# A change to a kernel

A Trainium2 kernel in raw Bass. Each change is traced through the code before it is run; then its result is given, and at the end why.

## The inputs

From the reference program:

~~~python
D_MODEL = 1024
BATCH = 1
SEQ = 512
DEPTH = 2
HEAD_DIM = 64
N_HEADS = D_MODEL // HEAD_DIM
A_KV_HEADS = 4
CMP_BLOCK = 32
CMP_STRIDE = 16
CMP_HIDDEN = 256
SEL_BLOCK = 64
N_SELECT = 16
WINDOW_A = 512
QUERY_BLOCK = 128
B_KV_HEADS = 2
WINDOW_B = 128
N_A_LAYERS = max(1, DEPTH // 2)
D_FF = 2816
CONV_WIDTH = 3
ROPE_THETA = 10000.0
EPS = 1e-6
NEG = -1e30
FORCE = 1e6
A_SPLIT = [N_HEADS * HEAD_DIM] + [A_KV_HEADS * HEAD_DIM] * 6 + [3 * N_HEADS]
A_IN_COLS = sum(A_SPLIT)
N_EVEN = (DEPTH + 1) // 2
N_ODD = DEPTH // 2
BLOCK = 128
A_HEADS = 8
A_KV_HEADS_2 = 2
A_GROUP = A_HEADS // A_KV_HEADS_2
A_HEAD_DIM = D_MODEL // 16
A_WINDOW = 128
A_WIDTH = A_HEADS * A_HEAD_DIM
A_KV_WIDTH = A_KV_HEADS_2 * A_HEAD_DIM
B_WIDTH = D_MODEL // 2
POOL_WINDOWS = (2, 4, 8, 16)
B_GROUPS = len(POOL_WINDOWS)
B_GROUP_DIM = B_WIDTH // B_GROUPS
EVEN_IN = A_WIDTH + 2 * A_KV_WIDTH + B_WIDTH
C_HEADS = 8
C_NOPE = 64
C_ROPE = 32
C_VDIM = 64
C_Q_RANK = D_MODEL // 4
D_BLOCKS = 8
def setup_inputs(seed=0):
    out = dict(first_inputs(seed))
    for name, value in second_inputs(seed + 1).items():
        if name != "x":
            out[name + "_2"] = value
    return out
def setup_inputs(seed=0):
    import zlib
    import numpy as np
    out = dict(_drawn_inputs(seed))
    spreads = {}
    factors = {'norm_attn': 5.98,
     'kv_norm': 8.0,
     'b_sinks': 13.401,
     'e_norm_mix_2': 4.47,
     'e_sink_2': 8.0,
     'e_pool_scale_2': 4.854,
     'o_norm_mix_2': 10.96,
     'o_g_cq_2': 42.315,
     'o_g_ckv_2': 47.186,
     'o_conv_b_2': 23.68,
     'o_lru_ba_2': 200.0,
     'o_lru_bx_2': 64.0,
     'final_norm_2': 23.195,
     'norm_mlp_2': 7.159}
    for name, (base, spread) in spreads.items():
        noise = np.random.default_rng([zlib.crc32(name.encode()), seed]).standard_normal(out[name].shape)
        drawn = base * np.exp(spread * noise) if base else spread * noise
        out[name] = jnp.asarray(drawn.astype(out[name].dtype))
    for name, factor in factors.items():
        out[name] = (out[name] * factor).astype(out[name].dtype)
    return out
~~~

## The kernel

This version passes the check below. Parts that the changes do not touch are left out, as marked.

~~~python
from contextlib import ExitStack
import numpy as np
import concourse.bass as bass
from concourse import mybir
F32 = mybir.dt.float32
F32R = mybir.dt.float32r
BF16 = mybir.dt.bfloat16
ALU = mybir.AluOpType
ACT = mybir.ActivationFunctionType
AX_X = mybir.AxisListType.X
P = 128
SEQ = 512
QT = SEQ // P
DM = 1024
KD = DM // P
HD = 64
EPS = 1e-6
NEG = -1e30
NEG_FIRST = 3e38
THETA = 10000.0
UNIT = 16 * P
LINE = 64
LEAD = LINE // 4
NSA_HEADS, NSA_GROUPS = 16, 4
CMP_STRIDE, CMP_BLOCK, CMP_HIDDEN = 16, 32, 256
CMP_N = SEQ // CMP_STRIDE
HALF_TOK = SEQ // 2
CMP_WIN = CMP_N - 1
FFN_TILES = 2816 // P
MLP_TILES = 4096 // P
MLA_HEADS, MLA_NOPE, MLA_ROPE = 8, 64, 32
MLA_QK = MLA_NOPE + MLA_ROPE
LRU_TILES = 4
LRU_C = 8.0
POOL_WINDOWS = (2, 4, 8, 16)
POOL_PAD = 8
POOL_LEN = SEQ + 2 * POOL_PAD
CHUNK = 8
LAYERS = ("nsa", "ffn", "swa", "ffn", "even", "mlp", "odd", "mlp")
PHASES = {
    "nsa": (("cmp_in", 2), ("k", 2), ("cmp_w1", 4), ("q", 3), ("gate", 1), ("q_last", 1), ("v", 2), ("out", 4)),
    "swa": (("q", 3), ("kv", 1), ("q_last", 1), ("out", 4)),
    "even": (("u", 2), ("kv", 1), ("q", 1), ("pool", 1), ("q_last", 1), ("out", 4)),
    "odd": (("xr", 2), ("cq", 1), ("gates0", 1), ("ckv", 1), ("xg0", 1), ("gates1", 1), ("xg1", 1), ("uq", 1),
            ("ukv", 1), ("out", 4)),
    "ffn": (("in0", 16), ("out0", 4), ("in2", 6), ("out1", 4), ("out2", 4)),
    "mlp": (("in0", 8), ("out0", 4), ("in2", 4), ("out1", 4), ("in3", 4), ("out2", 4), ("out3", 4)),
}
OUTER = {
    "ffn": {"out0": (8, 0, 8), "out1": (8, CHUNK, 16), "out2": (6, 0, 22)},
    "mlp": {"out0": (8, 0, 4), "out1": (8, CHUNK, 8), "out2": (8, 0, 12), "out3": (8, CHUNK, 16)},
}
INNER = {
    "ffn": {"in0": (0, 0), "in2": (0, 16)},
    "mlp": {"in0": (0, 0), "in2": (0, 8), "in3": (CHUNK, 12)},
}
LAST_PHASE = {"nsa": "out", "swa": "out", "even": "out", "odd": "out", "ffn": "out2", "mlp": "out3"}
# ... lines 58 to 63 stand in the diff
def totals(layers, amount):
    out, n = [], 0
    for kind in layers:
        out.append(n)
        n += amount.get(kind, 0)
    return out + [n]
def unit_plan(layers):
    first, n = [], 0
    for kind in layers:
        at = {}
        for name, count in PHASES[kind]:
            at[name] = n
            n += count
        first.append(at)
    return first, n
def vector_columns():
    at, n = {}, 0
    for name, cols in (
        ("norm_attn0", 8), ("norm_attn1", 8), ("norm_ffn0", 8), ("norm_ffn1", 8), ("kv_norm", 8),
        ("e_norm", 8), ("o_norm", 8), ("norm_mlp0", 8), ("norm_mlp1", 8), ("final1", 8), ("final", 8),
        ("pool_scale", 4), ("g_cq", 2), ("g_ckv", 1), ("conv_w", 16), ("conv_b", 4),
        ("lru_ba", 8), ("lru_bx", 8), ("lru_lam", 8),
        ("ffn_w0", 132), ("ffn_b0", 44), ("ffn_w1", 132), ("ffn_b1", 44), ("cmp_pos", 32), ("eps", 1), ("eps2", 1), ("fold", 8),
    ):
        at[name] = n
        n += cols
    return at, -(-n // LEAD) * LEAD
VEC, VEC_N = vector_columns()
class Steps:
    def __init__(self):
        self.n, self.term, self.stack = 0, 0, []
    def tick(self):
        self.n += 1
        return self.n + self.term
    def enter(self, i, per):
        self.stack.append((self.n, self.term, per))
        self.term = self.term + i * per
    def leave(self, times):
        n, self.term, per = self.stack.pop()
        assert self.n - n == per, (self.n - n, per)
        self.n = n + times * per
def rows_of(head):
    return slice(HD * (head % 2), HD * (head % 2) + HD)
def span(t, n=1):
    return slice(t * P, (t + n) * P)
def build_program(nc, d, layers=LAYERS):
    first, n_units = unit_plan(layers)
    L_END = len(layers)
    with ExitStack() as ctx:
# ... lines 113 to 163 left out
        QUERY = {"nsa": mids["q_all"], "swa": mids["q_all"], "even": mids["q_even"]}
# ... lines 165 to 217 left out
        c_max, c_sum, c_inv = (sb(f"c_{x}", [P, 2, 16]) for x in ("max", "sum", "inv"))
# ... lines 219 to 227 left out
        row_sum = sb("row_sum", [P, 8])
        inv_sum = sb("inv_sum", [P, 8])
# ... lines 230 to 232 left out
        D = ctx.enter_context(nc.psum_tensor("D", [P, 4, SEQ], F32))
# ... lines 234 to 252 left out
        d_free = [sem("d_free0"), sem("d_free1")]
# ... lines 254 to 287 left out
        sink_in = sem("sink_in")
        scored = sem("scored")
        maxed = sem("maxed")
        exped = sem("exped")
        normed = sem("normed")
        inverted = sem("inverted")
# ... lines 294 to 307 left out
        c_normed = sem("c_normed")
# ... lines 309 to 355 left out
        units_before = totals(layers, {k: t * QT * BRANCHES[k] for k, t in TILES.items()})
        tiles_before = totals(layers, TILES)
        qpairs_before = totals(layers, {"nsa": 4, "swa": 4, "even": 2})
        late_before = totals(layers, {"nsa": 0, "swa": 1, "even": 1})
        krope_before = totals(layers, {"nsa": 2, "swa": 1, "even": 1})
        v_before = totals(layers, {"swa": 1, "even": 1})
        sinks_before = totals(layers, {k: TILES[k] * QT for k in SINK0})
        tables_before = totals(layers, {k: 1 for k in ROTARY})
        NAMES = {"nsa": ["norm_attn0"], "swa": ["norm_attn1"], "even": ["e_norm"], "odd": ["o_norm"],
                 "ffn": ["norm_ffn0", "norm_ffn1"], "mlp": ["norm_mlp0", "norm_mlp1"]}
        nth = [layers[:l].count(kind) for l, kind in enumerate(layers)]
        GAIN = [VEC[NAMES[kind][nth[l]]] for l, kind in enumerate(layers)] + [VEC["final"]]
        def two_norms(norm):
            return 0 < norm < L_END and layers[norm] == "even"
# ... lines 370 to 383 left out
        def attention_units(kind):
            return [(t, qt, branch) for t in range(TILES[kind]) for qt in range(QT)
                    for branch in range(BRANCHES[kind])]
        def key_blocks(kind, qt):
            first_block = {"nsa": 0, "swa": max(qt - 1, 0), "even": max(qt - 1, 0), "odd": 0}[kind]
            last_block = {"nsa": qt, "swa": qt, "even": min(qt + 1, QT - 1), "odd": QT - 1}[kind]
            return list(range(first_block, last_block + 1))
        def edge_masks(kind, qt):
            blocks = key_blocks(kind, qt)
            if kind == "nsa":
                return masks[:, 5 - len(blocks):5, :]
            if kind == "swa":
# ... lines 396 to 398 left out
            return masks[:, 3:5, :] if blocks[0] == qt else masks[:, 0:2, :]
        def probs(kind, a):
            return prob[:, a % 2] if kind == "odd" else prob_4[:, a % 4]
        def pair_of(a):
            return 2 * (a % 4)
        def query_of(kind, t, o, qt):
            if kind == "odd":
                return mla_qn[rows_of(o), t, span(qt)]
            return QUERY[kind][rows_of(o), t, span(qt)]
        def keys_of(kind, t, o, qt, branch):
            blocks = key_blocks(kind, qt)
            cols = span(blocks[0], len(blocks))
            if kind == "nsa":
                return kdup[rows_of(o), t // 2, branch, cols]
            if kind == "odd":
                return mla_kn[rows_of(o), t, cols]
            return kd2[rows_of(o), t // (TILES[kind] // 2), cols]
        def values_of(kind, t, o, block, branch):
            if kind == "nsa":
                return vall[:, block, branch, t // 2, :]
            if kind == "odd":
# ... lines 420 to 423 left out
        def gate_of(t, o, qt, branch):
            c = 3 * (2 * t + o) + 1 + branch
            return gates[:, qt, c:c + 1]
# ... lines 427 to 456 left out
        def _(pe):
# ... lines 458 to 518 left out
            def feed_forward(l, kind, at):
                for name, count in PHASES[kind]:
                    u0 = at[name]
                    if name in INNER[kind]:
# ... lines 523 to 528 left out
                        with pe.Fori(0, (count - done) // 2) as i:
                            for j in range(2):
                                project(u0 + done + j, x_norm, i=i)
                    else:
                        ks, slot, units = OUTER[kind][name]
                        pe.wait_ge(mid_low, inner_before[l] + units)
# ... lines 535 to 542 left out
            def scores(kind, unit, a):
                t, qt, branch = unit
                par, w = a % 2, len(key_blocks(kind, qt))
                alone = kind != "odd"
                for o in range(2):
                    last = nc.tensor.matmul(X[:, 2 * par + o, 0:w * P], query_of(kind, t, o, qt),
                                            keys_of(kind, t, o, qt, branch), start=True, stop=alone,
                                            skip_group_check=not alone)
                if kind == "odd":
                    for o in range(2):
                        rows = rotary_rows(t, o)
                        last = nc.tensor.matmul(X[:, 2 * par + o, :], mla_qr[rows, t // 2, span(qt)], mla_kr[rows, :],
                                                start=False, stop=True, skip_group_check=True)
                last.then_inc(scored, 1)
            def turn(kind, unit, a):
                for o in range(2):
                    for j in range(len(key_blocks(kind, unit[1]))):
                        last = nc.tensor.transpose(D[:, o, span(j)], probs(kind, a)[:, o, span(j)], ident[:, :])
                last.then_inc(turned, 1)
            def times_values(kind, unit, a, end):
                t, qt, branch = unit
                blocks = key_blocks(kind, qt)
                for j, b in enumerate(blocks):
                    for o in range(2):
                        last = nc.tensor.matmul(D[rows_of(o), 2 + t % 2, span(qt)], values_of(kind, t, o, b, branch),
                                                prob_t[:, a % 2, o, span(j)],
                                                start=kind != "nsa" and j == 0,
                                                stop=end if kind == "nsa" else j == len(blocks) - 1,
                                                skip_group_check=True)
                last.then_inc(pv_done, 1)
            def compressed_scores(l, g):
                pe.wait_ge(q_ready, qpairs_before[l] + g + 1)
                if g == 0:
                    pe.wait_ge(gate_ready, 1)
                    pe.wait_ge(cmp_z, 2)
                else:
                    pe.wait_ge(c_shifted, g)
                for side in range(2):
                    nc.tensor.matmul(X[:, 2 + side, 0:HALF_TOK], ident_b[:, :],
                                     mask_c[:, side * HALF_TOK:(side + 1) * HALF_TOK], start=True, stop=True)
                for qt in range(QT):
                    for n in range(2):
                        c = (2 * qt + n) * CMP_N
                        for side in range(2):
                            last = nc.tensor.matmul(X[:, 2 + side, c:c + CMP_N],
                                                    QUERY["nsa"][rows_of(side), 2 * g + n, span(qt)],
                                                    kc_all[rows_of(side), g, :], start=False, stop=True,
                                                    skip_group_check=True)
                last.then_inc(c_scored, 1)
            def compressed_turn(g, out):
                pe.wait_ge(c_normed, g + 1)
                for qt in range(QT):
                    last = nc.tensor.transpose(out[:, span(qt)], c_prob[:, g % 2, span(qt)], ident[:, :])
                last.then_inc(c_turned, 1)
            def compressed_values(t):
                for o in range(2):
                    r = slice(64 * o + CMP_N * (t % 2), 64 * o + CMP_N * (t % 2) + CMP_N)
                    nc.tensor.matmul(D[rows_of(o), 2 + t % 2, :], vc_all[r, t // 2, :], c_prob_t[r, t // 2, :],
                                     start=True, stop=False, skip_group_check=True)
            def attend(kind, l, u=None):
                units, a0 = attention_units(kind), units_before[l]
                count, per = len(units), QT * BRANCHES[kind]
                lag = LAG[kind]
                for s in range(count + lag + 1):
                    if s < count:
                        if kind == "swa" and units[s] == (6, 0, 0) or kind == "even" and units[s] == (2, 0, 0):
                            pe.wait_ge(q_ready, qpairs_before[l + 1])
                        if s >= 2 and kind == "odd":
                            pe.wait_ge(exped, a0 + s - 1)
                        elif s >= 2:
                            pe.wait_ge(maxed, a0 + s - 1)
                        scores(kind, units[s], a0 + s)
                    if s == 1 and kind in SINK0:
                        last_swap(u)
                    if kind == "nsa" and s in (3, 6):
                        g = s // 3 + 1
                        if g == 3:
                            pe.wait_ge(c_evac, 3)
                        compressed_turn(g, D[:, 3, :])
                    if 0 <= s - lag < count:
                        n = s - lag
                        pe.wait_ge(normed, a0 + n + 1)
                        if kind != "odd":
                            pe.wait_ge(second_normed, a0 + n + 1)
                        if n >= 1:
                            pe.wait_ge(evac, a0 + n)
                        elif kind == "nsa":
                            for v in range(u, u + 2):
                                pe.wait_ge(d_free[v % 2], v // 2 + 1)
                        elif kind in SINK0:
                            pe.wait_ge(q_half, late_before[l] + 1)
                        turn(kind, units[n], a0 + n)
                    if 0 <= s - lag - 1 < count:
                        n = s - lag - 1
                        t = n // per
                        if n % per == 0:
                            if t >= 2:
                                pe.wait_ge(ao_low, tiles_before[l] + t - 1)
                            if kind == "nsa":
                                pe.wait_ge(c_evac, 4 if t % 2 else t // 2 + 1)
                                compressed_values(t)
                        pe.wait_ge(evac, a0 + n + 1)
                        times_values(kind, units[n], a0 + n, n % per == per - 1)
            def swap(u, out):
                pe.wait_ge(d_free[u % 2], u // 2 + 1)
                for j in range(2):
                    last = nc.tensor.matmul(out[:, j, :], perm[:, :], zq[:, j, :], start=True, stop=True)
                last.then_inc(q_rot, 1)
            def query_swap(u, pair):
                return lambda: swap(u, X[:, 2 * pair:2 * pair + 2, :])
            def last_swap(u):
                swap(u, D[:, 2 * (u % 2):2 * (u % 2) + 2, :])
            def attention_ends(kind, l):
                pe.wait_ge(ao_low, tiles_before[l] + TILES[kind])
            def out_product(l, at):
                with pe.Fori(0, 2) as i:
                    for j in range(2):
                        project(at["out"] + j, x_mid(0), i=i)
            def key_swap(u, pair):
                pe.wait_ge(d_free[u % 2], u // 2 + 1)
                nc.tensor.matmul(X[:, 2 * pair, :], perm[:, :], kz2[:, :], start=True, stop=True).then_inc(k_rot, 1)
                for t in range(QT):
                    last = nc.tensor.transpose(X[:, 2 * pair + 1, span(t)], vz2[:, span(t)], ident[:, :])
                last.then_inc(v_turned, 1)
            def nsa_values(l, u):
                for z in range(2):
                    unit_arrives(u + z)
                    for k in range(4):
                        for t in range(QT):
# ... lines 672 to 776 left out
            def swa(l, at):
# ... lines 778 to 788 left out
                attend("swa", l, at["q_last"])
                attention_ends("swa", l)
                out_product(l, at)
            def even(l, at):
# ... lines 793 to 810 left out
                attend("even", l, at["q_last"])
                attention_ends("even", l)
# ... lines 813 to 827 left out
            def odd(l, at):
# ... lines 829 to 889 left out
                attend("odd", l)
                pe.wait_ge(yd_low, 4)
                attention_ends("odd", l)
                out_product(l, at)
            programs = {"nsa": nsa, "swa": swa, "even": even, "odd": odd}
# ... lines 895 to 903 left out
        def _(act):
# ... lines 905 to 924 left out
            def gain_high(l, t):
                if layers[l] == "swa":
# ... lines 927 to 1013 left out
            def feed_forward(l, kind, at):
                for name, count in PHASES[kind]:
                    u0 = at[name]
                    if name in INNER[kind]:
                        slot, before = INNER[kind][name]
                        def unit(k, i=0):
                            if kind == "ffn":
                                if not isinstance(i, int) or k + 2 <= count:
                                    split_high(u0 + k + 2, i)
                                ffn_unit(l, u0 + k, conv_before[l] + before + k, slot + k, before + k, i)
                            else:
                                split_high(u0 + k + 1, i)
                                mlp_unit(u0 + k, inner_before[l] + before + k, slot + 2 * k, i)
                        done, tail = 0, 0
                        if kind == "ffn":
                            tail = 2
                            if name != "in0":
                                split_high(u0 + 1)
                        if name == "in0":
                            split_high(u0 + 1)
                            rstd_copy(l)
                            if kind == "ffn":
                                unit(0)
                            else:
                                mlp_unit(u0, inner_before[l], slot)
                            unit(1)
                            done = 2
                        times = (count - done - tail) // 2
                        with act.Fori(0, times) as i:
                            steps.enter(i, 0 if kind == "ffn" else 2)
                            for j in range(2):
                                unit(done + j, i)
                            steps.leave(times)
                        for k in range(count - tail, count):
                            unit(k)
                    elif name != LAST_PHASE[kind]:
                        with act.Fori(0, 2) as i:
                            for j in range(2):
                                split_high(u0 + j + 1, i)
                last_phase(l)
            def compressed_copy(g, turned_in):
                act.wait_ge(c_turned, g + 1)
                copy(c_prob_t[:, g, :], turned_in).then_inc(c_evac, 1)
            def attend(kind, l, u_out):
                units, a0 = attention_units(kind), units_before[l]
                count, per = len(units), QT * BRANCHES[kind]
                lag = LAG[kind]
                for s in range(count + lag + 2):
                    if kind == "nsa" and s in (4, 7):
                        compressed_copy(s // 3 + 1, D[:, 3, :])
                    if 0 <= s - lag < count:
                        a = a0 + s - lag
                        w = len(key_blocks(kind, units[s - lag][1])) * P
                        act.wait_ge(turned, a + 1)
# ... lines 1068 to 1080 stand in the diff
                            x = X[:, 2 * (a % 2) + o, 0:w] if kind == "odd" else p[:, o, 0:w]
                            ins = nc.scalar.activation(p[:, o, 0:w], x, ACT.Exp, bias=neg_max[:, c + o:c + o + 1],
                                                       scale=1.0 if kind == "odd" else -1.0,
                                                       accum_out=row_sum[:, c + o:c + o + 1])
                        ins.then_inc(exped, 1)
                    if s >= lag + 2 and (s - lag - 2) % per == per - 1:
                        t = (s - lag - 2) // per
                        act.wait_ge(pv_done, a0 + s - lag - 1)
                        copy(mid[:, t, 0, :], D[:, 2 + t % 2, :]).then_inc(ao_high, 1)
                    if kind == "odd" and s in (4, 8, 9):
                        for t in {4: (0,), 8: (1,), 9: (2, 3)}[s]:
                            act.wait_ge(yd_done, t + 1)
                            copy(mid[:, 4 + t, 0, :], lru_x[:, t, :]).then_inc(yd_high, 1)
                    if HIGH_STEP <= s < HIGH_STEP + 8:
                        high_piece(u_out + (s - HIGH_STEP) // 4, (s - HIGH_STEP) % 4)
            def queries_out(l, u, n):
                used(u)
                if n >= 1:
                    act.wait_ge(q_ready, qpairs_before[l] + n)
                s = u % 2
                copy(zq[:, :, :], D[:, 2 * s:2 * s + 2, :]).then_inc(d_free[s], 1)
            def key_value(u):
                used(u)
                s = u % 2
                copy(kz2[:, :], D[:, 2 * s, :])
                copy(vz2[:, :], D[:, 2 * s + 1, :]).then_inc(d_free[s], 1)
            def values_out(l, bank):
                act.wait_ge(v_turned, v_before[l] + 1)
                for t in range(QT):
                    ins = copy(va2[:, t, :, :], X[:, bank, span(t)].rearrange("p (g e) -> p g e", g=2),
                               scale=rstd_t[:, t:t + 1])
                ins.then_inc(v_ready, 1)
            def load_exp():
                nc.scalar.activation(warm[:, :], vec[:, VEC["eps"]:VEC["eps"] + 1], ACT.Exp)
            def nsa(l, at):
                load_tables(l)
                u = at["cmp_in"]
                parts = pos_x[:, 0:64].rearrange("p (n h j) -> p n h j", h=2, j=2)
                copy(parts[:, :, 0, :], vec[:, VEC["cmp_pos"]:VEC["cmp_pos"] + 32]
                     .rearrange("p (n j) -> p n j", j=2)).then_inc(cmp_high, 1)
                split_high(u + 1)
                rstd_copy(l)
                split_high(at["k"])
                for kv in range(2):
                    act.wait_ge(d_free[(u + kv) % 2], (u + kv) // 2 + 1)
                    copy(cmp_x[:, kv, 0], cmp_f[:, kv]).then_inc(cmp_high, 1)
                    if kv == 0:
                        split_high(at["k"] + 1)
# ... lines 1129 to 1193 left out
            def swa(l, at):
# ... lines 1195 to 1208 left out
                attend("swa", l, at["out"])
                last_phase(l)
            def even(l, at):
# ... lines 1212 to 1233 left out
                attend("even", l, at["out"])
                last_phase(l)
            def odd(l, at):
# ... lines 1237 to 1353 left out
                attend("odd", l, at["out"])
# ... lines 1355 to 1364 left out
            programs = {"nsa": nsa, "swa": swa, "even": even, "odd": odd}
# ... lines 1366 to 1375 left out
        def _(dve):
# ... lines 1377 to 1399 left out
            def gain_low(l, t):
                dve.wait_ge(xg_high, 4 * splits_before[l] + 1 + t)
                if layers[l] == "swa":
# ... lines 1403 to 1412 left out
            def rstd(norm):
                if two_norms(norm):
# ... lines 1415 to 1420 left out
                    nc.vector.reciprocal(block_rstd[:, :], two_rms[:, 0:QT])
                    nc.vector.reciprocal(rstd_t[:, :], two_rms[:, QT:]).then_inc(rstd_done, 1)
                    return
                dve.wait_ge(rms_done, norm + 1)
                nc.vector.reciprocal(rstd_t[:, :], rms_t[:, :]).then_inc(rstd_done, 1)
# ... lines 1426 to 1524 left out
            def feed_forward(l, kind, at):
                if kind == "ffn":
                    nc.vector.memset(conv_in[:, :, :, LEAD - 2:LEAD], 0.0)
                for name, count in PHASES[kind]:
                    u0 = at[name]
                    if name in INNER[kind]:
                        _, before = INNER[kind][name]
                        def unit(k, i=0, split=True):
                            if split and kind != "ffn":
                                split_low(u0 + k + 1, i)
                            if kind == "ffn":
                                ffn_unit(l, u0 + k, conv_before[l] + before + k, inner_before[l] + before + k,
                                         before + k, not isinstance(i, int) or k + 2 <= count, i)
# ... lines 1538 to 1551 left out
                        times = (count - done - tail) // 2
# ... lines 1553 to 1557 left out
                        for k in range(count - tail, count):
# ... lines 1559 to 1570 left out
            def recurrence_inputs(t):
                for n in range(2 * t, 2 * t + 2):
                    b = lru_ri[:, n % 4, 1, :]
                    dve.wait_ge(lru_root, n + 1)
                    ins = nc.vector.tensor_tensor(b, b, lru_ri[:, n % 4, 0, :], ALU.mult)
                link(ins)
            def recurrence(n):
                out, a, b = lru_ri[:, n % 4, 0, :], decay(n), lru_ri[:, n % 4, 1, :]
                if n % 2:
                    out, a, b = out[:, ::-1], a[:, ::-1], b[:, ::-1]
                nc.vector.tensor_tensor_scan(out, a, b, 0.0, ALU.mult, ALU.add).then_inc(lru_used, 1)
            def both_ways(t):
                m = 2 * t % 4
                dve.wait_ge(lru_used, 2 * t + 2)
                nc.vector.tensor_tensor(lru_x[:, t, :], lru_ri[:, m, 0, :], lru_ri[:, m + 1, 0, :],
                                        ALU.add).then_inc(lru_sum, 1)
            def gated(t):
                dve.wait_ge(lru_sum, t + 1)
                dve.wait_ge(gelu_done, t // 2 + 1)
                nc.vector.tensor_tensor(lru_x[:, t, :], lru_x[:, t, :], lru_g[:, t, :], ALU.mult).then_inc(yd_done, 1)
            def gated_low(t):
                dve.wait_ge(yd_high, t + 1)
                low(mid[:, 4 + t, 1, :], lru_x[:, t, :], mid[:, 4 + t, 0, :]).then_inc(yd_low, 1)
            def recurrence_step(s):
                if s == 0:
                    recurrence_inputs(2)
                if s == 1:
                    recurrence(4)
                if s == 2:
                    recurrence(5)
                if s == 3:
                    both_ways(2)
                    gated(0)
                if s == 4:
                    recurrence_inputs(3)
                if s == 5:
                    recurrence(6)
                if s == 6:
                    recurrence(7)
                if s == 7:
                    both_ways(3)
                    gated(1)
                if s == 8:
                    gated(2)
                    gated(3)
                if s == 9:
                    gated_low(0)
                    gated_low(1)
# ... lines 1619 to 1624 stand in the diff
                lag = LAG[kind]
                for s in range(count + lag + 2):
                    if kind in SINK0 and s in (2, 4, 5):
                        late_rotary(kind, l, n_late, u_late, (2, 4, 5).index(s))
                    if kind == "nsa" and s in (2, 4):
                        compressed_norm(s // 2 + 1)
                    if s < count:
                        a = a0 + s
                        b, c, w = 2 * (a % 2), pair_of(a), len(key_blocks(kind, units[s][1])) * P
                        dve.wait_ge(scored, a + 1)
                        if kind == "odd":
                            ins = nc.vector.tensor_reduce(neg_max[:, c:c + 2], X[:, b:b + 2, 0:w], AX_X, ALU.max,
                                                          negate=True)
                        else:
                            if s >= 4:
                                dve.wait_ge(turned, a - 3)
                            for o in range(2):
                                least = NEG_FIRST
                                if kind in SINK0:
                                    head = SINK0[kind] + 2 * units[s][0] + o
                                    least = sinks[:, head:head + 1]
                                blocks = "p (m k) -> p m k"
                                ins = nc.vector.tensor_tensor_reduce(
                                    probs(kind, a)[:, o, 0:w].rearrange(blocks, k=P),
# ... lines 1649 to 1669 stand in the diff
                        low(mid[:, t, 1, :], D[:, 2 + t % 2, :], mid[:, t, 0, :]).then_inc(ao_low, 1)
                    if kind == "odd":
                        recurrence_step(s)
                    if LOW_STEP <= s < LOW_STEP + 8:
                        low_piece(u_out + (s - LOW_STEP) // 4, (s - LOW_STEP) % 4)
            def query_rotary(kind, l, n, pair):
                two, scale = [P, 2, SEQ], HD ** -0.5
                dve.wait_ge(q_rot, qpairs_before[l] + n + 1)
                nc.vector.scalar_tensor_tensor(zq[:, :, :], zq[:, :, :], scale, cos[:, :].unsqueeze(1).to_broadcast(two),
                                               ALU.mult, ALU.mult)
                link(nc.vector.scalar_tensor_tensor(rope_t[:, :, :], X[:, 2 * pair:2 * pair + 2, :], scale,
                                                    sin[:, :].unsqueeze(1).to_broadcast(two), ALU.mult, ALU.mult))
                nc.vector.tensor_tensor(QUERY[kind][:, 2 * n:2 * n + 2, :], zq[:, :, :], rope_t[:, :, :],
                                        ALU.add).then_inc(q_ready, 1)
                dve.wait_ge(q_ready, qpairs_before[l] + n + 1)
            def late_rotary(kind, l, n, u, part):
                two, scale = [P, 2, SEQ], HD ** -0.5
                if part == 0:
                    dve.wait_ge(q_rot, qpairs_before[l] + n + 1)
                    nc.vector.scalar_tensor_tensor(rope_t[:, :, :], D[:, 2 * (u % 2):2 * (u % 2) + 2, :], scale,
                                                   sin[:, :].unsqueeze(1).to_broadcast(two), ALU.mult,
                                                   ALU.mult).then_inc(q_half, 1)
                elif part == 1:
                    link(nc.vector.scalar_tensor_tensor(zq[:, :, :], zq[:, :, :], scale,
                                                        cos[:, :].unsqueeze(1).to_broadcast(two), ALU.mult, ALU.mult))
                else:
                    dve.wait_ge(q_half, late_before[l] + 1)
                    nc.vector.tensor_tensor(QUERY[kind][:, 2 * n:2 * n + 2, :], zq[:, :, :], rope_t[:, :, :],
                                            ALU.add).then_inc(q_ready, 1)
            def compressed_max(g):
                buf = g % 2
                view = X[:, 2:4, 0:HALF_TOK].rearrange("p s (n c) -> p s n c", c=CMP_N)
                top = c_max[:, buf].rearrange("p (s n) -> p s n", s=2)
                dve.wait_ge(c_scored, g + 1)
                link(nc.vector.tensor_reduce(top, view, AX_X, ALU.max))
                shifted = c_shift[:, buf].rearrange("p (t s n c) -> p s t n c", t=QT, s=2, c=CMP_N)
                for side in range(2):
                    ins = nc.vector.tensor_tensor(
                        shifted[:, side], view[:, side].rearrange("p (t n) c -> p t n c", t=QT),
                        top[:, side].rearrange("p (t n) -> p t n", t=QT).unsqueeze(3).to_broadcast([P, QT, 2, CMP_N]),
                        ALU.subtract)
                ins.then_inc(c_shifted, 1)
            def compressed_norm(g):
                buf = g % 2
                prob_c = c_prob[:, buf].rearrange("p (n c) -> p n c", c=CMP_N)
                dve.wait_ge(c_exped, g + 1)
                link(nc.vector.tensor_reduce(c_sum[:, buf], prob_c, AX_X, ALU.add))
                link(nc.vector.reciprocal(c_inv[:, buf], c_sum[:, buf]))
# ... lines 1718 to 1808 left out
            def swa(l, at):
# ... lines 1810 to 1815 left out
                for n in range(3):
                    split_low((q + 2, at["kv"], at["q_last"])[n])
                    query_rotary("swa", l, n, n % 2)
                key_rotary(l, 2)
                attend("swa", l, at["out"], 3, at["q_last"])
                last_phase(l)
            def even(l, at):
# ... lines 1823 to 1870 left out
                query_rotary("even", l, 0, 0)
                attend("even", l, at["out"], 1, at["q_last"])
                last_phase(l)
            def odd(l, at):
# ... lines 1875 to 1936 left out
                for n in range(2):
                    r = lat_r[:, 4 * n:4 * n + 4]
                    dve.wait_ge(lat_rms, n + 1)
                    nc.vector.reciprocal(r, r).then_inc(lat_rstd, 1)
# ... lines 1941 to 1971 left out
                attend("odd", l, at["out"])
                last_phase(l)
            def lru_constants():
# ... lines 1975 to 1983 left out
                link(nc.vector.reciprocal(rest, s2))
# ... lines 1985 to 2003 left out
            programs = {"nsa": nsa, "swa": swa, "even": even, "odd": odd}
# ... lines 2005 to 2007 left out
                else:
                    programs[kind](l, first[l])
                if l == 0:
                    lru_constants()
            rstd(L_END)
            dve.wait_ge(rstd_x, L_END + 1)
            two = [P, 2, SEQ]
            for t in range(KD // 2 - 1):
                pair = h[:, 2 * t:2 * t + 2, :]
                dve.wait_ge(h_gained, t + 1)
                nc.vector.tensor_tensor(pair, pair, X[:, 2, :].unsqueeze(1).to_broadcast(two),
                                        ALU.mult).then_inc(out_ready, 1)
        @block.gpsimd
        def _(pool):
            steps = Steps()
            def link(ins):
                ins.then_inc(pool_step, 1)
                pool.wait_ge(pool_step, steps.tick())
            def add_squares(t):
                link(nc.gpsimd.tensor_tensor(sq[:, :], h[:, t, :], h[:, t, :], ALU.mult))
                return nc.gpsimd.tensor_tensor(ssum[:, :], ssum[:, :], sq[:, :], ALU.add)
            def squares_of_last_phase(l):
                u0 = last_units(l)
                pool.wait_ge(ms_done, l + 1)
                link(nc.gpsimd.memset(ssum[:, :], 0.0))
                with pool.Fori(0, 2) as i:
                    steps.enter(i, 8)
                    for j in range(2):
                        pool.wait_ge(d_free[(u0 + j) % 2], (u0 + j) // 2 + 1 + i)
                        for k in range(2):
                            link(add_squares(4 * i + 2 * j + k))
                    steps.leave(2)
                nc.gpsimd.tensor_scalar(ssum[:, :], ssum[:, :], 1.0, None, ALU.mult).then_inc(sq_done, 1)
            def attend(kind, l):
                units, a0 = attention_units(kind), units_before[l]
                count = len(units)
                if kind in SINK0:
                    pool.wait_ge(sinks_negated, 1)
                    pool.wait_ge(w_used, first[l]["q_last"] + 1)
                for s in range(count + 1):
                    if kind in SINK0 and s < count:
                        a, (t, qt, _) = a0 + s, units[s]
                        w = len(key_blocks(kind, qt)) * P
                        head = SINK0[kind] + 2 * t
                        if s >= 4:
                            pool.wait_ge(turned, a - 3)
                        nc.gpsimd.tensor_copy(prob_4[:, a % 4, :, w:w + 1],
                                              sinks[:, head:head + 2].unsqueeze(2)).then_inc(sink_in, 1)
                    if s >= 1:
# ... lines 2057 to 2065 stand in the diff
                pool.wait_ge(mid_high, m + 1 + 2 * i)
                if kind == "ffn":
                    out, x, high = mid[:, slot + 2 * i, 1, :], ffn_y[:, buf, :], mid[:, slot + 2 * i, 0, :]
                else:
                    s = bass.ds(slot + 4 * i, 2)
                    out, x, high = mid[:, s, 1, :], mlp_u[:, buf], mid[:, s, 0, :]
                nc.gpsimd.tensor_tensor(out, x, high.bitcast(F32), ALU.subtract).then_inc(mid_low, 1)
            for l, kind in enumerate(layers):
                at = first[l]
                if kind in INNER:
                    for name, count in PHASES[kind]:
                        if name not in INNER[kind]:
                            continue
                        slot, before = INNER[kind][name]
                        with pool.Fori(0, count // 2) as i:
                            for j in range(2):
                                m = inner_before[l] + before + j
                                buf = (conv_before[l] + before + j if kind == "ffn" else at[name] + j) % 2
                                inner_low(kind, m, slot + j * (1 if kind == "ffn" else 2), i)
                if kind in LAG and kind != "odd":
                    attend(kind, l)
                if not wide_norm(l + 1):
                    squares_of_last_phase(l)
            pool.wait_ge(rstd_in, splits_before[L_END] + 1)
            pool.wait_ge(h_gained, KD // 2)
            pair = h[:, KD - 2:KD, :]
            nc.gpsimd.tensor_tensor(pair, pair, rstd_b[:, :].unsqueeze(1).to_broadcast([P, 2, SEQ]),
                                    ALU.mult).then_inc(last_ready, 1)
def unit_of(w, outs, ks):
    return w.reshape(ks, P, outs, P).transpose(1, 2, 0, 3).reshape(P, outs * ks * P)
def pack_weights(x, layers):
    units = []
    def add(*parts):
        unit = np.zeros((P, UNIT), np.float32)
        at = 0
        for p in parts:
            unit[:, at:at + p.shape[1]] = p
            at += p.shape[1]
        units.append(unit)
    def add_out(w, ks=KD):
        for n in range(4):
            add(unit_of(w[:, n * 256:(n + 1) * 256], 2, ks))
    def moving(w):
        return w.reshape(-1, P, w.shape[1]).transpose(1, 0, 2).reshape(P, -1)
    nth = {"ffn": 0, "mlp": 0}
    for kind in layers:
        if kind == "nsa":
            w = x["a_w_in"][0]
            q, kc, vc, ks, vs, kw, vw, gl = np.split(w, np.cumsum([DM] + [256] * 6), axis=1)
# ... lines 2115 to 2130 left out
        elif kind == "swa":
# ... lines 2132 to 2136 left out
        elif kind == "even":
# ... lines 2138 to 2145 left out
        elif kind == "odd":
# ... lines 2147 to 2198 left out
    return np.stack(units)
# ... lines 2200 to 2221 left out
def constants():
    def table(dim, pos, rows, first_row, sign=False):
        half = dim // 2
        inv = np.float32(THETA) ** (-np.arange(half, dtype=np.float32) / np.float32(half))
        ang = pos.astype(np.float32)[None, :] * inv[:, None]
# ... lines 2227 to 2293 left out
~~~

## The check

Each version is built for the chip and then run in the instruction-level simulator with its race detector on. The run must end, and the outputs must be finite and agree with the reference within bounds. A version can fail by a data race, a semaphore race, a deadlock, NaN or inf, wrong values, a read of memory that it has not written, or a refusal by the build. The simulator fills memory that was never written with NaN and refuses most reads of bytes that still belong to an earlier tile.

## Change 1, to the kernel above

~~~diff
--- before.py
+++ after.py
@@ -58,6 +58,7 @@
 HIGH_STEP, LOW_STEP = 6, 11
 TILES = {"nsa": 8, "swa": 8, "even": 4, "odd": 4}
 BRANCHES = {"nsa": 2, "swa": 1, "even": 1, "odd": 1}
+EXP_LAG = {"nsa": 1, "swa": 1, "even": 1, "odd": 0}
 LAG = {"nsa": 3, "swa": 3, "even": 3, "odd": 2}
 SINK0 = {"swa": 0, "even": NSA_HEADS}
 ROTARY = ("nsa", "swa", "even", "odd")
@@ -1068,13 +1069,14 @@
                         if s >= lag + 2:
                             act.wait_ge(pv_done, a - 1)
                         copy(prob_t[:, a % 2, :, 0:w], D[:, 0:2, 0:w]).then_inc(evac, 1)
-                    if s < count:
-                        a = a0 + s
+                    if 0 <= s - EXP_LAG[kind] < count:
+                        n = s - EXP_LAG[kind]
+                        a = a0 + n
                         c, p = pair_of(a), probs(kind, a)
-                        w = len(key_blocks(kind, units[s][1])) * P + (kind in SINK0)
+                        w = len(key_blocks(kind, units[n][1])) * P + (kind in SINK0)
                         act.wait_ge(maxed, a + 1)
                         if kind in SINK0:
-                            act.wait_ge(sink_in, sinks_before[l] + s + 1)
+                            act.wait_ge(sink_in, sinks_before[l] + n + 1)
                         if kind == "odd" and s >= 2:
                             act.wait_ge(turned, a - 1)
                         for o in range(2):
@@ -1619,6 +1621,21 @@
                 if s == 10:
                     gated_low(2)
                     gated_low(3)
+            def scale_unit(kind, l, units, n):
+                a = units_before[l] + n
+                t, qt, branch = units[n]
+                c, w = pair_of(a), len(key_blocks(kind, qt)) * P
+                dve.wait_ge(exped, a + 1)
+                nc.vector.reciprocal(inv_sum[:, c:c + 2], row_sum[:, c:c + 2]).then_inc(inverted, 1)
+                dve.wait_ge(inverted, a + 1)
+                for o in range(2 if kind == "odd" else 1):
+                    p = probs(kind, a)[:, o, 0:w]
+                    inv = inv_sum[:, c + o:c + o + 1]
+                    if kind == "nsa":
+                        ins = nc.vector.tensor_scalar(p, p, inv, gate_of(t, o, qt, branch), ALU.mult, ALU.mult)
+                    else:
+                        ins = nc.vector.tensor_scalar(p, p, inv, None, ALU.mult)
+                ins.then_inc(normed, 1)
             def attend(kind, l, u_out, n_late=None, u_late=None):
                 units, a0 = attention_units(kind), units_before[l]
                 count, per = len(units), QT * BRANCHES[kind]
@@ -1649,21 +1666,9 @@
                                     X[:, b + o, 0:w].rearrange(blocks, k=P), edge_masks(kind, units[s][1]),
                                     -1.0, least, ALU.add, ALU.min, neg_max[:, c + o:c + o + 1])
                         ins.then_inc(maxed, 1)
-                    if 0 <= s - 1 < count:
-                        a = a0 + s - 1
-                        t, qt, branch = units[s - 1]
-                        c, w = pair_of(a), len(key_blocks(kind, qt)) * P
-                        dve.wait_ge(exped, a + 1)
-                        nc.vector.reciprocal(inv_sum[:, c:c + 2], row_sum[:, c:c + 2]).then_inc(inverted, 1)
-                        dve.wait_ge(inverted, a + 1)
-                        for o in range(2 if kind == "odd" else 1):
-                            p = probs(kind, a)[:, o, 0:w]
-                            inv = inv_sum[:, c + o:c + o + 1]
-                            if kind == "nsa":
-                                ins = nc.vector.tensor_scalar(p, p, inv, gate_of(t, o, qt, branch), ALU.mult, ALU.mult)
-                            else:
-                                ins = nc.vector.tensor_scalar(p, p, inv, None, ALU.mult)
-                        ins.then_inc(normed, 1)
+                    n = s - 1 - EXP_LAG[kind]
+                    if 0 <= n < count:
+                        scale_unit(kind, l, units, n)
                     if s >= lag + 2 and (s - lag - 2) % per == per - 1:
                         t = (s - lag - 2) // per
                         dve.wait_ge(ao_high, tiles_before[l] + t + 1)
@@ -2057,9 +2062,10 @@
                         a, (t, qt, branch) = a0 + s - 1, units[s - 1]
                         c, w = pair_of(a) + 1, len(key_blocks(kind, qt)) * P
                         p, inv = prob_4[:, a % 4, 1, 0:w], inv_sum[:, c:c + 1]
-                        pool.wait_ge(inverted, a + 1)
                         if kind == "nsa":
+                            pool.wait_ge(inverted, a + 1)
                             link(nc.gpsimd.tensor_tensor(inv, inv, gate_of(t, 1, qt, branch), ALU.mult))
+                        pool.wait_ge(normed, a + 1)
                         ins = nc.gpsimd.tensor_tensor(p, p, inv.to_broadcast([P, w]), ALU.mult)
                         ins.then_inc(second_normed, 1)
             def inner_low(kind, m, slot, i=0):
~~~

### Trace

1. Hunks in order.
   - Constants: `EXP_LAG` is new, 1 for nsa, swa and even, 0 for odd.
   - Scalar `attend`: the Exp of unit n moves to step s = n + EXP_LAG. It touches `prob_4`/`prob`, `neg_max`, `row_sum`, `maxed`, `sink_in`, `turned`, `exped`.
   - Vector `scale_unit`: a new helper holding the old reciprocal and multiply on `inv_sum`, `row_sum`, `inverted`, `normed`.
   - Vector `attend`: scaling of unit n moves to step n + 1 + EXP_LAG.
   - GpSimd `attend`: `inverted` is waited only for nsa; every kind waits `normed` before multiplying half 1.

2. Names and scope. In the scalar loop, `a`, `n`, `p` and `w` are reassigned. The later ao_high copy uses `a0 + s - lag - 1` and its own `t`, and `high_piece` uses `s`, so no stale name is consumed. In the vector loop the later `t` is assigned from `s`. `gate_of`, `probs`, `pair_of` and `key_blocks` belong to the enclosing function, and `units_before[l] + n` equals the old a. `sinks_before[l] + n + 1` names unit n's sink write. The helper's operands are unchanged from the removed block, so they raise no new legality question.

3. Odd. With EXP_LAG 0, n = s in the Exp and n = s-1 in the scaling, so `turned, a - 1` keeps its meaning. GpSimd does not run `attend` for odd. The stream is as it was.

4. Trip coverage for lag 3. Loops on Scalar and Vector have count + 5 steps. The Exp runs at s = 1..count and scaling at s = 2..count+1, so every unit is visited once. GpSimd handles unit count-1 at s = count. For even (count 16) the last scaling is at s = 17 of 0..20. Every semaphore total is kept.

5. Does the first fill deadlock? Local unit numbers are used.
   - PE s=0 and s=1 score units 0 and 1 freely. Vector s=0 maxes unit 0, s=1 unit 1.
   - Scalar s=0 does no Exp; s=1 waits `maxed` of unit 0 and, with sinks, GpSimd's step-0 copy.
   - Vector s=2 may run `late_rotary` part 0, waiting `q_rot`; PE issues that swap at s=1. It then maxes unit 2 (PE s=2 needs only unit 0 maxed) and scales unit 0, whose Exp is at Scalar s=1.
   - GpSimd s=1 waits `normed` of unit 0, met by Vector s=2, which does not wait for GpSimd step 1.
   - PE s=3 scores unit 3 after unit 1 is maxed, then turns unit 0 after `normed`, `second_normed` and `q_half`. All come from steps already shown to finish.

6. Middle trip, s = 10.
   - PE scores 10 after max 8, then turns unit 7, needing `normed` 7 (Vector s=9), `second_normed` 7 (GpSimd s=8) and evacuation of unit 6 (Scalar s=9).
   - Vector s=10 needs score 10 and, by `turned, a - 3`, the turn of unit 6 (PE s=9). It then scales unit 8, needing Exp 8 at Scalar s=9.
   - Scalar s=9 first evacuates unit 6 (turned at PE s=9), waiting `pv_done` for unit 4 (PE s=8). Its Exp 8 needs max 8 and sink 8.
   - GpSimd sink 8 is step 8, after its multiply of unit 6, which needs `normed` 6 from Vector s=8. Up to that increment, the step needs only score 8, turn 4 and Exp 6.
   Each dependency reaches an earlier trip or an earlier position in the same trip, so there is no cycle here.

7. Does the longer GpSimd wait close a cycle with the sinks? Exp s needs sink s, which sits behind multiply s-2, which needs `normed` s-2, which needs Exp s-2. The chain descends by two units and ends at unit 0 or 1. The sink's `turned, a - 3` is turn s-4, whose `second_normed` is GpSimd step s-3. This closes as well.

8. Tile-end waits. With per = 4, t = 0, Vector s=8 waits `ao_high`; Scalar emits it at s=8 after evacuating unit 5 and Exp 7. Turn 5 is PE s=8 and needs `normed` 5, done at Vector s=7; max 7 is done at Vector s=7. `pv_done` of unit 3 is PE s=7. PE's `ao_low` wait for t=2 is at s=12 and needs tile 0, lowered at Vector s=8. For nsa per is 8: Vector s=12 waits tile 0, with the same offsets.

9. Compressed branch. Vector s=2 and s=4 normalise g=2 and 3; PE turns them at s=3 and s=6; Scalar copies at s=4 and s=7. The copy at s=4 precedes Exp 3, and up to its compressed turn PE s=3 needs max 1 and `c_normed` 3 only. Since g=3 at PE s=6 waits `c_evac` 3, it needs Scalar s=4, reachable because PE s=3 has issued the turn. The `c_exped` producers are in left-out lines, but the printed scalar `attend` contains none, so the shift inside it does not move them.

10. Are four buffers still enough with the Exp one step later? The masked scores of unit a sit in `prob_4[a % 4]` and its maximum in `neg_max[:, 2*(a%4)]`. The next writer is Vector max a+4, which waits `turned` covering unit a. PE's turn of a waits both norm semaphores, each following Exp a. So neither buffer can be overwritten while the Exp reads it. `row_sum` is rewritten by Exp a+4, behind max a+4, behind that same turn, so reciprocal a has read it. `inv_sum` is rewritten by reciprocal a+4, also after `second_normed` a.

11. PSUM. For non-odd kinds the Exp reads `p`, not `X`, so PE's reuse of the X pair on `maxed, a0 + s - 1` still covers its only shown reader, the Vector max. The D evacuation and `pv_done` guards are unmoved. No bank gains an access.

12. Does dropping `inverted` for swa and even leave GpSimd's `inv` read unordered? Vector waits `dve.wait_ge(inverted, a + 1)` before the multiply carrying `normed`, so `normed` at a+1 implies the reciprocal has landed. The Trainium skill's PSUM page states that engine-attached updates fire on completion, and the increment is on the multiply itself. `normed` has the Vector queue as its sole shown incrementer, once per unit including odd, so a+1 is the right count.

13. nsa on GpSimd: `inv` is column c+1, multiplied by the gate after `inverted`, while Vector reads only column c because the range is 1. The gate product is followed by `link`, which waits on its completion, before the use. Halves 0 and 1 of `p` are disjoint. The sink at column w of unit a is read by Exp up to w+1 after `sink_in`, and Vector's max writes only 0:w.

14. Vector neighbours: max s and scale s-2 now adjoin; they use buffers s%4 and (s-2)%4, distinct in `prob_4`, `neg_max` and `row_sum`. The same-engine read of `inv_sum` is fenced by the `inverted` wait, as the Vector page's stale-scalar warning demands.

15. Weighing: no fault was found. The riskiest access is the delayed Exp read of `prob_4` and `neg_max` against max a+4, closed by `dve.wait_ge(turned, a - 3)` with PE's `normed` and `second_normed` waits before `turn`. The forecast is a pass, with some residue for left-out piece and table-load waits.

Verdict before the run: it passes the check (chance of passing: 90 in 100).

### Result

The version failed with a data race.

~~~text
PsumBankConflict: PSUM bank conflict (core 0): PE WRITE(D) and the earlier Activation READ(D) both use PSUM bank 3, partitions 0-31, and nothing orders them: the earlier instruction is Activation instruction #65 and engine PE is only synchronized with Activation instructions through #62.
Prior Instruction I-8195 : ACT Activation out=[dt.float32@vall_set+512:[[2048, 128], [1, 512]]] in=[dt.float32@D_set+1536:[[2048, 128], [1, 512]], 0, dt.float32@rstd_t_set+1:[[4, 128], [1, 1]], 0] func=ActivationFunctionType.Copy  update:S[d_free1]++1
Current Instruction I-986 :  PE Matmult wait:S[c_normed]>=3 out=[dt.float32@D_set+1536:[[2048, 128], [1, 128]]] in=[dt.float32@ident_set:[[128, 128], [1, 128]], dt.float32@c_prob_set:[[1024, 128], [1, 128]]] start_tensor_calc=True stop_tensor_calc=True is_transpose=True tile_size=(128, 128) tile_position=(0, 0) 
~~~

## Trying a fix

The Tensor engine's transpose, waiting `c_normed` >= 3, writes D bank 3 while Activation #65, a value copy into `vall` that raises `d_free1`, may still read it. The transpose is `compressed_turn(2, D[:, 3, :])` at s = 3; the `d_free` waits follow it, before `turn` of unit 0. Earlier, Vector scaled unit 0 at s = 1, waiting `exped`, before `compressed_norm(2)` at s = 2, so `c_normed` 3 implied Exp 0 and likely every earlier Activation copy. `n = s - 1 - EXP_LAG[kind]` moves that scaling behind `compressed_norm(2)`; the Tensor engine then knows Activation only through #62. A repair must wait for both value units before the transpose. Moving the existing waits keeps the delay. For g = 3, program order and `c_evac` 3 already cover bank 3.

~~~diff
--- before.py
+++ after.py
@@ -620,4 +620,7 @@
                         if g == 3:
                             pe.wait_ge(c_evac, 3)
+                        else:
+                            for v in range(u, u + 2):
+                                pe.wait_ge(d_free[v % 2], v // 2 + 1)
                         compressed_turn(g, D[:, 3, :])
                     if 0 <= s - lag < count:
@@ -628,7 +631,4 @@
                         if n >= 1:
                             pe.wait_ge(evac, a0 + n)
-                        elif kind == "nsa":
-                            for v in range(u, u + 2):
-                                pe.wait_ge(d_free[v % 2], v // 2 + 1)
                         elif kind in SINK0:
                             pe.wait_ge(q_half, late_before[l] + 1)
~~~

The `d_free` waits name the very increment on Activation #65, and now stand before the first write of bank 3 and still before `turn` of unit 0. Counts are unchanged. The value copies likely precede Activation's `attend`, so they need no `c_turned` 3 and no cycle arises. The remaining risk is another order that rested on the early `exped` wait, in `swa` or `even` or in left-out lines; the printed guards there look direct. Chance of passing: 85 in 100.

The patched version passed the check.

The run confirms that waiting for both value units before the g = 2 transpose cures the fault; the patched version was not run on a chip. The change's delay stays whole. "A repair must wait for both value units" is too strict: the copy that the message names raises `d_free1`, so the wait on `d_free[1]` orders the reported pair, though that wait alone was not run. The deletion under `turn` was not tested alone, but its waits now stand earlier on the same queue. "the first write of bank 3" is too wide: the value products that Activation copies were written there before. That those copies precede `attend` rests on left-out lines.

## Why change 1 failed

The rule, from the Trainium skill's PSUM page, is that a TensorE write and a ScalarE read of one bank and quadrant must be ordered. Before the change, Vector's wait for the first Exp carried that order into `c_normed`.

A chip is exposed too: the page describes a collision error and wrong reads, and an early transpose would overwrite values not yet copied. How often the timing would meet was not run.

The trace in hindsight. Step 9 left out the deciding question. For PE s=3 up to `compressed_turn`, it rightly says "PE s=3 needs max 1 and `c_normed` 3 only" and takes this as proof of progress, never asking who last read `D[:, 3, :]`. Step 11 leaves out the same question with "The D evacuation and `pv_done` guards are unmoved": the explicit guards stayed, but the implied one moved.

The printed PE loop showed the gap: with lag 3, the nsa waits on `d_free[v % 2]` under `n == 0` also fall at s=3, yet stand after `compressed_turn`. The patched version puts them before it. Step 9 looked at `c_exped` producers only for the compressed branch's own data. The buffer-reuse argument of step 10 recounts correctly, but does not bear on this pair.

To carry over. When a wait is moved later on one engine's queue, list each semaphore that queue increments between the old and new place, and check whether a consumer relied on it for the ordering the wait carried, PSUM bank reuse included.
